# A change to a kernel

A Trainium2 kernel in raw Bass for eight cores. Each change is traced through the code before it is run; then its result is given, and at the end why.

## The inputs

From the reference program:

~~~python
D_MODEL = 2048
BATCH = 4
SEQ = 2048
DEPTH = 1
N_META = 16
D_MIX = D_MODEL
D_LRU = D_MIX // 2
D_CONF = D_MIX - D_LRU
LRU_HEADS = 16
LRU_HEAD_DIM = D_LRU // LRU_HEADS
LRU_CONV_WIDTH = 4
CONF_KERNEL = 31
LRU_C = 8.0
EPS = 1e-6
IN_COLS = 2 * D_LRU + 3 * D_CONF
def setup_inputs(seed: int = 0) -> dict:
    key = jax.random.key(seed)
    ks = jax.random.split(key, 24)
    f32 = jnp.float32
    n = lambda k, shape, s: jax.random.normal(k, shape, f32) * s
    x = n(ks[0], (BATCH, SEQ, D_MODEL), 1.0)
    meta_tokens = n(ks[1], (N_META, D_MODEL), 1.0)
    pre_norm_w = 1.0 + n(ks[2], (DEPTH, D_MODEL), 0.02)
    post_norm_w = 1.0 + n(ks[3], (DEPTH, D_MODEL), 0.02)
    w_in = n(ks[4], (DEPTH, D_MODEL, IN_COLS), D_MODEL ** -0.5)
    b_in = n(ks[5], (DEPTH, IN_COLS), 0.01)
    lru_conv_w = n(ks[6], (DEPTH, LRU_CONV_WIDTH, D_LRU), LRU_CONV_WIDTH ** -0.5)
    lru_conv_b = n(ks[7], (DEPTH, D_LRU), 0.01)
    w_gate_a = n(ks[8], (DEPTH, LRU_HEADS, LRU_HEAD_DIM, LRU_HEAD_DIM), LRU_HEAD_DIM ** -0.5)
    b_gate_a = n(ks[9], (DEPTH, D_LRU), 0.01)
    w_gate_x = n(ks[10], (DEPTH, LRU_HEADS, LRU_HEAD_DIM, LRU_HEAD_DIM), LRU_HEAD_DIM ** -0.5)
    b_gate_x = n(ks[11], (DEPTH, D_LRU), 0.01)
    a_c = jax.random.uniform(ks[12], (DEPTH, D_LRU), f32, 0.9, 0.999)
    a0 = a_c ** (1.0 / LRU_C)
    lru_lambda = jnp.log(a0) - jnp.log1p(-a0)
    conf_dw_w = n(ks[13], (DEPTH, CONF_KERNEL, D_CONF), CONF_KERNEL ** -0.5)
    conf_dw_b = n(ks[14], (DEPTH, D_CONF), 0.01)
    conf_ln_w = 1.0 + n(ks[15], (DEPTH, D_CONF), 0.02)
    conf_ln_b = n(ks[16], (DEPTH, D_CONF), 0.01)
    conf_pw_w = n(ks[17], (DEPTH, D_CONF, D_CONF), D_CONF ** -0.5)
    conf_pw_b = n(ks[18], (DEPTH, D_CONF), 0.01)
    w_out = n(ks[19], (DEPTH, D_MIX, D_MODEL), D_MIX ** -0.5)
    return {
        "x": x, "meta_tokens": meta_tokens,
        "pre_norm_w": pre_norm_w, "post_norm_w": post_norm_w,
        "w_in": w_in, "b_in": b_in,
        "lru_conv_w": lru_conv_w, "lru_conv_b": lru_conv_b,
        "w_gate_a": w_gate_a, "b_gate_a": b_gate_a,
        "w_gate_x": w_gate_x, "b_gate_x": b_gate_x,
        "lru_lambda": lru_lambda,
        "conf_dw_w": conf_dw_w, "conf_dw_b": conf_dw_b,
        "conf_ln_w": conf_ln_w, "conf_ln_b": conf_ln_b,
        "conf_pw_w": conf_pw_w, "conf_pw_b": conf_pw_b,
        "w_out": w_out,
    }
~~~

## The kernel

This version passes the check below. Parts that the changes do not touch are left out, as marked.

~~~python
import contextlib
import numpy as np
import concourse.bass as bass
import concourse.mybir as mybir
from concourse.bass_utils import run_bass_kernel_spmd
F32 = mybir.dt.float32
BF16 = mybir.dt.bfloat16
I32 = mybir.dt.int32
ALU = mybir.AluOpType
AF = mybir.ActivationFunctionType
AX = mybir.AxisListType
D = 2048
DC = 1024
# ... lines 14 to 16 left out
KT = 16
NWIN = 6
NQ = 8
PT = [(0, 348), (348, 346), (694, 346)]
OT = [(0, 512), (512, 512)]
GC_BANK = [0, 1, 2, 5]
# ... lines 23 to 34 stand in the diff
).split()
# ... lines 36 to 42 stand in the diff
    return (1, h) if j == 2 else (j - 1, h)
def u_bank(j, h):
    if j < 2:
        return {(0, 0): 0, (1, 0): 2, (0, 1): 4, (1, 1): 0}[(j, h)]
    return 0 if h == 1 else 2
def chain_n(own, j, t):
    return 5 * j + (3 if own else 0) + t + 1
CHAIN = []
for _s in range(9):
    if _s > 0:
        CHAIN += [("cv", True, _s - 1, 0), ("cv", True, _s - 1, 1), ("r", True, _s - 1, 0), ("i", True, _s - 1, 0),
                  ("r", True, _s - 1, 1), ("i", True, _s - 1, 1)]
    if _s < 8:
        CHAIN += [("cv", False, _s, 0), ("cv", False, _s, 1), ("cv", False, _s, 2), ("r", False, _s, 0),
# ... lines 57 to 67 stand in the diff
    if n < 0:
        return {-3: (S.a_ub, u_n(7, 1)), -2: (S.v_v, u_n(7, 1)), -1: (S.a_ub, u_n(7, 0))}[n]
    j, i = n // 7, n % 7
    if i < 3:
        return S.v_xp, 3 * j + i + 1
    if i < 5:
        return S.a_g, 2 * j + i - 2
    return S.v_xo, 2 * j + i - 4
def win_q(kind, j):
    return {"ub": 2 * j, "ua": 2 * j + 1, "x": 16 + 2 * j, "g": 17 + 2 * j, "gc": 32 + j}[kind]
WIN_COL = ([c for j in range(8) for c in (24 + j, 16 + j)] + [c for j in range(8) for c in (j, 8 + j)]
           + list(range(32, 40)))
def win_free(S, q):
    if q < 16:
        return (S.t_ubh if q % 2 == 0 else S.t_uah), q // 2 + 1
    if q < 32:
        return (S.t_xo if q % 2 == 0 else S.t_g), 2 * ((q - 16) // 2) + 2
    return S.t_gc, 2 * (q - 32) + 2
def build_program():
    nc = bass.Bass("TRN2", target_bir_lowering=False)
    def din(name, shape):
        return nc.dram_tensor(name, list(shape), F32, kind="ExternalInput").ap()
# ... lines 90 to 94 left out
    pw_d = din("pw_w", (DC, DC))
# ... lines 96 to 101 left out
    out_d = nc.dram_tensor("out", [TO, D], F32, kind="ExternalOutput").ap()
    vd_d = nc.dram_tensor("vd", [DC, NQ, 132], BF16, kind="Internal").ap()
# ... lines 104 to 120 left out
    with stack:
        S = Sems()
# ... lines 123 to 128 left out
        def place(name, dims, dt, off=None):
            n = int(np.prod(dims)) * (2 if dt == BF16 else 4)
            if off is None:
                off = at[0]
                at[0] = off + (n + 31) // 32 * 32
            assert off % 4 == 0 and off + n <= SB_BYTES, (name, off, n)
            t = nc.alloc_sbuf_tensor_at(name, [128] + list(dims), dt, offset=base + off)
            return t.ap()
        vecs = place("vecs", (512,), F32)
        ident = place("ident", (128,), BF16)
        onesblk = place("onesblk", (128,), BF16)
        MU = place("mu", (128,), F32)
        MSQ = place("msq", (128,), F32)
        RSTD = place("rstd", (128,), F32)
        cb0 = at[0]
        CB = [place("cb%d" % i, (512,), BF16) for i in range(2)]
        C2B = [place("c2b%d" % i, (512,), BF16) for i in range(2)]
        iota_i = place("iota_i", (128,), I32, cb0)
        iota_b = place("iota_b", (128,), I32, cb0 + 512)
        iota_f = place("iota_f", (128,), F32, cb0 + 1024)
        iota_g = place("iota_g", (128,), F32, cb0 + 1536)
        iota_h = place("iota_h", (128,), F32, cb0 + 2048)
        row1 = place("row1", (128,), F32, cb0 + 2560)
        wg0 = at[0]
        wga = place("wga", (8, 128), BF16)
# ... lines 154 to 159 left out
        HNT = place("hnt", (KT, TO), BF16)
        hntp0 = at[0]
        HNTP = place("hntp", (KT, TP), BF16)
        win0 = at[0]
        WIN = [place("win%d" % i, (KT, 128), BF16) for i in range(NWIN)]
# ... lines 165 to 177 left out
        XL = [place("xl%d" % i, (2080,), BF16) for i in range(2)]
# ... lines 179 to 196 left out
        PW = [place("pw%d" % i, (DC,), BF16, hntp0 + 16384 + i * 2048) for i in range(8)]
        ST = place("st", (8, NQ, 128), BF16, dg0)
        TT = [place("tt0", (NQ, 8, 16), BF16, dg0 + 16384), place("tt1", (NQ, 8, 16), BF16, to0 + 12288)]
        WHOME = ([wx0, cb0, dg40, dg40 + 4096, wg0]
                 + [win0 + (win_q("gc", m) % NWIN) * 4096 for m in range(2, 7)] + [cv0 + m * 4096 for m in range(6)])
        XE = [place("xe%d" % i, (D,), F32, hnt0 + i * 16384) for i in range(2)]
        OUTT = [place("outt%d" % i, (D,), F32, hnt0 + 8192 + i * 16384) for i in range(2)]
        NPOST = place("npost", (D,), F32, tp0)
        JK2 = place("jk2", (512,), BF16, to0 + 8192)
        WOUT = [place("wout%d" % i, (D,), BF16, WHOME[i]) for i in range(16)]
        PSB = [nc.alloc_psum_tensor("ps%d" % b, [128, 512], F32).ap() for b in range(8)]
        PST = [PSB[b].bitcast(BF16).rearrange("p (a b) -> p a b", a=8) for b in range(8)]
# ... lines 209 to 218 left out
        ORS = [vcol("osq", 7 * i + 6) for i in range(8)]
# ... lines 220 to 225 left out
        d_xe = [S.d_xe0, S.d_xe1]
        d_out = [S.d_out0, S.d_out1]
# ... lines 228 to 231 left out
        TB = 6
# ... lines 233 to 241 left out
        def _(e):
            def transposes(i):
# ... lines 244 to 250 left out
                for k in range(KT):
                    ins = e.transpose(out=PST[TB + k // 8][:, k % 8, 0:n],
# ... lines 253 to 256 left out
            def proj(q, out, rhs, k0=0, k1=KT):
                for k in range(k0, k1):
                    ins = e.matmul(out, lhsT=WIN[q % NWIN][:, k, :], rhs=rhs(k), start=(k == 0), stop=(k == KT - 1))
                return ins
            def glu_part(kind, j, i, n=1):
                e.wait_ge(S.a_tr, i + n)
                e.wait_ge(S.v_tr, i + n)
                h, o = i // 4, 128 * (i % 4)
                if i == 4 and j == 1:
                    e.wait_ge(S.a_ub if kind == "ub" else S.v_v, u_n(0, 0))
                q = win_q(kind, j)
                win_wait(q)
                ins = proj(q, PSB[u_bank(j, h) + (kind == "ua")][:, o:o + 128 * n],
                           lambda k: HNT[:, k, 128 * i:128 * (i + n)])
                if (i + n) % 4 == 0:
                    ins.then_inc(S.t_ub if kind == "ub" else S.t_ua, 1)
            def ub(j, h):
                e.wait_ge(S.a_ub, u_n(*u_before(j, h)))
                win_wait(win_q("ub", j))
                proj(win_q("ub", j), PSB[u_bank(j, h)], lambda k: HNT[:, k, 512 * h:512 * h + 512]).then_inc(S.t_ub, 1)
            def ua(j, h):
                e.wait_ge(S.v_v, u_n(*u_before(j, h)))
                win_wait(win_q("ua", j))
                proj(win_q("ua", j), PSB[u_bank(j, h) + 1], lambda k: HNT[:, k, 512 * h:512 * h + 512]).then_inc(S.t_ua, 1)
            def halo(j):
                e.wait_ge(S.a_tr, 9)
                e.wait_ge(S.v_tr, 9)
                if j > 0:
                    e.wait_ge(S.a_ubh, j)
                else:
                    e.wait_ge(S.a_ub, u_n(0, 1))
                proj(win_q("ub", j), PSB[4][:, 0:32], lambda k: HNTP[:, k, 1008:1040]).then_inc(S.t_ubh, 1)
                if j > 0:
                    e.wait_ge(S.v_vh, j)
                else:
                    e.wait_ge(S.v_v, u_n(0, 1))
                proj(win_q("ua", j), PSB[5][:, 0:32], lambda k: HNTP[:, k, 1008:1040]).then_inc(S.t_uah, 1)
            e.wait_ge(S.d_npre, 16)
            e.wait_ge(S.v_row, 1)
            for b in range(4):
                e.matmul(PSB[b], lhsT=row1[0:1, :], rhs=NROW[0:1, 512 * b:512 * b + 512], start=True,
                         stop=True).then_inc(S.t_np, 1)
            transposes(0)
            glu_part("ub", 0, 0)
            glu_part("ua", 0, 0)
            transposes(1)
            glu_part("ub", 0, 1)
            glu_part("ua", 0, 1)
            glu_part("ub", 1, 0, 2)
            transposes(2)
            glu_part("ub", 0, 2)
            glu_part("ua", 0, 2)
            transposes(3)
            glu_part("ub", 1, 2)
            glu_part("ua", 1, 0, 3)
# ... lines 312 to 317 stand in the diff
            halo(0)
# ... lines 319 to 326 stand in the diff
                ua(j, 1)
                if T_AT[j][1] is not None:
                    transposes(T_AT[j][1])
                halo(j)
            def slot_bank(n):
                sem, v = slot_free(S, n - 3)
                e.wait_ge(sem, v)
                return PSB[n % 3]
            def xp(j, t, k0=0, k1=KT):
                c0, n = PT[t]
                g = 7 * j + t
                bank = slot_bank(g) if k0 == 0 else PSB[g % 3]
                win_wait(win_q("x", j))
                ins = proj(win_q("x", j), bank[:, 0:n], lambda k: HNTP[:, k, c0:c0 + n], k0, k1)
                if k1 == KT:
                    ins.then_inc(S.t_xp, 1)
            def gate_g(j, h):
                bank = slot_bank(7 * j + 3 + h)
                win_wait(win_q("g", j))
                proj(win_q("g", j), bank, lambda k: HNT[:, k, 512 * h:512 * h + 512]).then_inc(S.t_g, 1)
            def xo(j, h, k0, k1):
                g = 7 * j + 5 + h
                bank = slot_bank(g) if k0 == 0 else PSB[g % 3]
                ins = proj(win_q("x", j), bank, lambda k: HNT[:, k, 512 * h:512 * h + 512], k0, k1)
                if k1 == KT:
                    ins.then_inc(S.t_xo, 1)
            def conv4(own, j, t):
# ... lines 354 to 357 left out
                if own:
                    e.wait_ge(S.v_xo, 2 * j + 2)
# ... lines 360 to 363 left out
                b = PSB[chain_bank("cv", own, j, t)]
                for k in range(4):
                    ins = e.matmul(b[:, 0:n], lhsT=dg4[:, j * 4 + k, :], rhs=XL[j % 2][:, o + k:o + k + n],
                                   start=(k == 0), stop=(k == 3))
                ins.then_inc(S.t_cv, 1)
            def gates(own, j, t):
                t0, n = (OT if own else PT)[t]
                xcb = XCBO if own else XCBP
                e.wait_ge(S.p_xcb, chain_n(own, j, t))
                sem, v = chain_free(S, "r", own, j, t)
                e.wait_ge(sem, v)
                e.matmul(PSB[chain_bank("r", own, j, t)][:, 0:n], lhsT=wga[:, j, :], rhs=xcb[:, t0:t0 + n],
                         start=True, stop=True).then_inc(S.t_ga, 1)
                sem, v = chain_free(S, "i", own, j, t)
                e.wait_ge(sem, v)
                e.matmul(PSB[chain_bank("i", own, j, t)][:, 0:n], lhsT=wgx[:, j, :], rhs=xcb[:, t0:t0 + n],
                         start=True, stop=True).then_inc(S.t_gx, 1)
            def conv31(g4):
                e.wait_ge(d_dg[g4 % 2], 16 * (g4 // 2 + 1))
                e.wait_ge(d_vp[g4 // 4], 128)
                if g4 == 0:
                    e.wait_ge(S.v_vh, 8)
                else:
                    e.wait_ge(S.v_c, g4)
                for i in range(4):
                    for m in range(5):
                        ins = e.matmul(PSB[5][:, 128 * i:128 * i + 128],
                                       lhsT=DG[g4 % 2][:, 40 * i + 8 * m:40 * i + 8 * m + 8, :].rearrange("p a b -> p (a b)"),
                                       rhs=VP[:, 4 * g4 + i, 4 - m:132 - m], start=(m == 0), stop=(m == 4))
                ins.then_inc(S.t_c31, 1)
            def stats(g4):
                e.wait_ge(S.a_cb, g4 + 1)
                for i in range(4):
                    ins = e.matmul(PSB[6][:, 0:128], lhsT=onesblk, rhs=CB[g4 % 2][:, 128 * i:128 * i + 128],
                                   start=(g4 == 0 and i == 0), stop=(g4 == 15 and i == 3))
# ... lines 399 to 406 stand in the diff
            e.wait_ge(S.d_dg4, 16)
            e.wait_ge(S.v_xlz, 2)
            e.wait_ge(S.d_wga, 16)
            e.wait_ge(S.d_wgx, 16)
            for j in range(8):
# ... lines 412 to 434 left out
                xo(j, 1, 8, KT)
                gates(False, j, 2)
                stats(2 * j)
                conv31(2 * j + 1)
            def turn_tokens(a):
# ... lines 440 to 446 stand in the diff
                ins.then_inc(S.t_t1, 1)
            def turn_channels(a):
                e.wait_ge(S.v_t1, a + 1)
                if a == 0:
                    e.wait_ge(S.a_r, 40)
                    e.wait_ge(S.a_i, 40)
                if a >= 2:
                    e.wait_ge(S.v_t2, a - 1)
                for q in range(NQ):
                    ins = e.transpose(out=PST[3 + a % 2][:, q, :], in_=TT[a % 2][:, q, :, :].rearrange("n g c -> n (g c)"),
                                      identity=ident)
                ins.then_inc(S.t_t2, 1)
            for m in range(16):
# ... lines 460 to 463 left out
                elif m == 3:
                    e.wait_ge(S.v_c, 16)
                else:
                    e.wait_ge(S.a_gc, m - 3)
                win_wait(win_q("gc", j))
                proj(win_q("gc", j), PSB[GC_BANK[m % 4]], lambda k: HNT[:, k, 512 * h:512 * h + 512]).then_inc(S.t_gc, 1)
# ... lines 470 to 473 left out
                elif m == 1:
                    gates(True, 7, 0)
                elif m == 2:
# ... lines 477 to 482 left out
            e.wait_ge(S.v_t2, 8)
            for m in range(16):
                hh, co = m // 8, m % 8
                if 4 <= m < 8:
                    e.wait_ge(S.a_gc, 9 + m)
                elif m >= 8:
                    e.wait_ge(S.v_pw, m - 7)
                for ci in range(8):
                    ins = e.matmul(PSB[PW_BANK[m % 8]], lhsT=PW[ci][:, co * 128:(co + 1) * 128],
                                   rhs=ST[:, ci, 4 * hh:4 * hh + 4, :].rearrange("p a b -> p (a b)"), start=(ci == 0), stop=(ci == 7))
                ins.then_inc(S.t_pw, 1)
            e.wait_ge(S.v_yl, 8)
            e.wait_ge(S.v_pw, 16)
            def outproj(i, dsl, cc):
                y = YL if cc < 8 else YC
                return e.matmul(PSB[(i % 2) * 4 + dsl], lhsT=y[:, cc % 8, i * 128:(i + 1) * 128],
                                rhs=WOUT[cc][:, dsl * 512:(dsl + 1) * 512], start=(cc == 0), stop=(cc == 15))
            for cc in range(15):
                if cc % 4 == 0:
                    e.wait_ge(d_wout[cc // 4], 64)
                for dsl in range(4):
                    outproj(0, dsl, cc)
            for dsl in range(4):
                outproj(0, dsl, 15).then_inc(S.t_op, 1)
# ... lines 507 to 513 stand in the diff
        @block.scalar
        def _(e):
            def squares(i):
                e.wait_ge(d_x[i % 4], 16 * (i // 4 + 1))
                if i > 0:
                    e.wait_ge(S.a_sq, i)
                n = rows(i)
                e.activation(out=JK[0:n, :], in_=XS[i % 4][0:n, :], func=AF.Square, accum_out=SQ[i]).then_inc(S.a_sq, 1)
            def root(i):
                e.wait_ge(S.v_sd, i + 1)
                e.activation(out=SD[i], in_=SD[i], func=AF.Sqrt).then_inc(S.a_sd, 1)
            def copy_t(i):
                e.wait_ge(S.t_tr, i + 1)
                dst, n = tr_dst(i, 0)
                e.activation(out=dst, in_=PST[TB][:, :, 0:n], func=AF.Copy).then_inc(S.a_tr, 1)
            def sigmoid_b(j, h):
                e.wait_ge(S.t_ub, u_n(j, h))
                if j >= 2:
                    e.wait_ge(S.v_v, u_n(j - 2, h))
                e.activation(out=SG[j % 2][:, 32 + 512 * h:544 + 512 * h], in_=PSB[u_bank(j, h)], func=AF.Sigmoid,
                             bias=vcol("b_in", 24 + j)).then_inc(S.a_ub, 1)
            def sigmoid_h(j):
                e.wait_ge(S.t_ubh, j + 1)
                if j >= 2:
                    e.wait_ge(S.v_vh, j - 1)
                e.activation(out=SG[j % 2][:, 0:32], in_=PSB[4][:, 0:32], func=AF.Sigmoid,
                             bias=vcol("b_in", 24 + j)).then_inc(S.a_ubh, 1)
            e.wait_ge(S.v_one, 1)
# ... lines 542 to 548 left out
            sigmoid_b(0, 0)
            sigmoid_b(1, 0)
            for i in range(6, 9):
                squares(i)
                copy_t(i - 1)
# ... lines 554 to 559 stand in the diff
            sigmoid_h(0)
# ... lines 561 to 567 stand in the diff
            copy_t(9)
            sigmoid_h(2)
            root(11)
            root(12)
            for j in (3, 4):
                sigmoid_b(j, 0)
                squares(13 + 2 * (j - 3))
                sigmoid_b(j, 1)
# ... lines 576 to 581 left out
            sigmoid_b(5, 0)
            sigmoid_b(5, 1)
# ... lines 584 to 586 left out
            sigmoid_b(6, 0)
            sigmoid_b(6, 1)
            copy_t(16)
            sigmoid_h(6)
            sigmoid_b(7, 0)
            sigmoid_b(7, 1)
            sigmoid_h(7)
            e.activation(out=vcol("tmp", 0, 8), in_=vcol("lam", 0, 8), func=AF.Exp, scale=-1.0).then_inc(S.a_lam, 1)
            e.wait_ge(S.a_lam, 1)
            e.activation(out=vcol("tmp", 0, 8), in_=vcol("tmp", 0, 8), func=AF.Ln, bias=vcol("one")).then_inc(S.a_lam, 1)
            def gate_r(own, j, t):
# ... lines 598 to 603 left out
                e.wait_ge(S.t_ga, chain_n(own, j, t))
                e.activation(out=(RO if own else RP)[:, t0:t0 + n], in_=PSB[chain_bank("r", own, j, t)][:, 0:n],
                             func=AF.Tanh, bias=vcol("hga", j), scale=0.5).then_inc(S.a_r, 1)
            def gate_i(own, j, t):
# ... lines 608 to 610 left out
                e.wait_ge(S.t_gx, chain_n(own, j, t))
                e.activation(out=(IO if own else IP)[:, t0:t0 + n], in_=PSB[chain_bank("i", own, j, t)][:, 0:n],
                             func=AF.Tanh, bias=vcol("hgx", j), scale=0.5).then_inc(S.a_i, 1)
            def decay(own, j):
# ... lines 615 to 617 left out
                e.wait_ge(S.a_r, last)
                e.activation(out=x, in_=r, func=AF.Exp, scale=vcol("cexp", j), bias=vcol("cexp", j)).then_inc(S.a_m2, 1)
                e.activation(out=r, in_=r, func=AF.Exp, scale=vcol("ch", j), bias=vcol("ch", j)).then_inc(S.a_a, 1)
            def mult(own, j):
                x = XO if own else XP
                e.wait_ge(S.a_m2, 2 * j + (2 if own else 1))
                e.activation(out=x, in_=x, func=AF.Sqrt, bias=vcol("qtr"), scale=-0.25).then_inc(S.a_m, 1)
            def silu_g(j, h):
                e.wait_ge(S.t_g, 2 * j + h + 1)
                e.activation(out=YL[:, j, 512 * h:512 * h + 512], in_=PSB[(7 * j + 3 + h) % 3], func=AF.Silu,
                             bias=vcol("b_in", 8 + j)).then_inc(S.a_g, 1)
            def casts(g4):
                e.wait_ge(S.v_c, g4 + 1)
                if g4 >= 2:
                    e.wait_ge(S.t_sq, g4 - 1)
                src = C[:, 4 * g4:4 * g4 + 4, :]
                e.activation(out=CB[g4 % 2].rearrange("p (a b) -> p a b", a=4), in_=src, func=AF.Copy).then_inc(S.a_cb, 1)
                e.activation(out=C2B[g4 % 2].rearrange("p (a b) -> p a b", a=4), in_=src, func=AF.Square).then_inc(S.a_c2, 1)
            e.wait_ge(S.v_set, 12)
            e.wait_ge(S.v_hb, 17)
            for j in range(8):
                if j > 0:
                    casts(2 * j - 1)
                    decay(False, j - 1)
                    gate_r(True, j - 1, 0)
                    gate_i(True, j - 1, 0)
# ... lines 644 to 647 left out
                if j > 0:
                    mult(False, j - 1)
                    mult(True, j - 1)
# ... lines 651 to 658 left out
            def silu_gc(m):
                j, h = m // 2, m % 2
                e.wait_ge(S.t_gc, m + 1)
                e.activation(out=YC[:, j, 512 * h:512 * h + 512], in_=PSB[GC_BANK[m % 4]], func=AF.Silu,
                             bias=vcol("b_in", 32 + j)).then_inc(S.a_gc, 1)
# ... lines 664 to 670 left out
            e.wait_ge(S.v_var, 1)
            e.activation(out=MSQ, in_=MSQ, func=AF.Ln, bias=vcol("eps")).then_inc(S.a_ln, 1)
            e.wait_ge(S.a_ln, 1)
            e.activation(out=RSTD, in_=MSQ, func=AF.Exp, scale=-0.5).then_inc(S.a_rstd, 1)
            def silu_s(a):
                e.wait_ge(S.v_cn, a + 1)
                for g in range(8 * a, 8 * a + 8):
                    e.activation(out=SP_[:, g, :], in_=C[:, g, :], func=AF.Silu, bias=vcol("lnbP", g),
                                 scale=vcol("lnwP", g)).then_inc(S.a_s, 1)
# ... lines 680 to 686 left out
            mult(False, 7)
            mult(True, 7)
# ... lines 689 to 702 left out
        def _(e):
# ... lines 704 to 724 left out
            def prep(i):
                e.wait_ge(S.a_sq, i + 1)
                e.tensor_scalar(out=SD[i], in0=SQ[i], scalar1=1.0 / D, scalar2=EPS, op0=ALU.mult,
                                op1=ALU.add).then_inc(S.v_sd, 1)
            def scale(i):
                n = rows(i)
                e.wait_ge(S.a_sd, i + 1)
                e.reciprocal(out=RS[i], in_=SD[i]).then_inc(S.v_rs, 1)
                if i >= 3:
                    e.wait_ge(S.t_tr, i - 2)
                e.wait_ge(S.v_rs, i + 1)
                e.scalar_tensor_tensor(out=HNB[i % 3][0:n, :], in0=XS[i % 4][0:n, :], scalar=RS[i], in1=NPRE[0:n, :],
                                       op0=ALU.mult, op1=ALU.mult).then_inc(S.v_hb, 1)
            def copy_t(i):
                e.wait_ge(S.t_tr, i + 1)
                dst, n = tr_dst(i, 8)
                e.tensor_copy(out=dst, in_=PST[TB + 1][:, :, 0:n]).then_inc(S.v_tr, 1)
            def glu(j, h):
                e.wait_ge(S.t_ua, u_n(j, h))
                e.wait_ge(S.a_ub, u_n(j, h))
                if j >= 3:
                    e.wait_ge(d_vd[j % 3], 16 * (j // 3))
                e.scalar_tensor_tensor(out=V[j % 3][:, 4 * h:4 * h + 4, 4:132],
                                       in0=PSB[u_bank(j, h) + 1].rearrange("p (q n) -> p q n", q=4),
                                       scalar=vcol("b_in", 16 + j),
                                       in1=SG[j % 2][:, 32 + 512 * h:544 + 512 * h].rearrange("p (q n) -> p q n", q=4),
                                       op0=ALU.add, op1=ALU.mult).then_inc(S.v_v, 1)
            def glu_h(j):
                e.wait_ge(S.t_uah, j + 1)
                e.wait_ge(S.a_ubh, j + 1)
                if j >= 3:
                    e.wait_ge(d_vd[j % 3], 16 * (j // 3))
                e.scalar_tensor_tensor(out=V[j % 3][:, :, 0:4], in0=PSB[5][:, 0:32].rearrange("p (n q) -> p q n", q=8),
                                       scalar=vcol("b_in", 16 + j),
                                       in1=SG[j % 2][:, 0:32].rearrange("p (n q) -> p q n", q=8),
                                       op0=ALU.add, op1=ALU.mult).then_inc(S.v_vh, 1)
                e.wait_ge(S.v_vh, j + 1)
                e.tensor_scalar(out=V[j % 3][:, :, 0:2], in0=V[j % 3][:, :, 0:2], scalar1=vcol("flag"), scalar2=None,
                                op0=ALU.mult).then_inc(S.v_vfix, 1)
            for b in range(4):
                e.wait_ge(S.t_np, b + 1)
                e.tensor_copy(out=NPRE[:, 512 * b:512 * b + 512], in_=PSB[b]).then_inc(S.v_np, 1)
            e.wait_ge(S.v_np, 4)
# ... lines 768 to 771 left out
                copy_t(i - 1)
                scale(i)
            glu(0, 0)
            glu(1, 0)
            for i in range(6, 9):
# ... lines 777 to 782 stand in the diff
            e.wait_ge(S.d_flag, 16)
            glu_h(0)
            glu_h(1)
            prep(9)
# ... lines 787 to 793 stand in the diff
            glu(2, 1)
            glu_h(2)
            scale(11)
            scale(12)
            for j in (3, 4):
                i = 13 + 2 * (j - 3)
                glu(j, 0)
                prep(i)
                copy_t(10 + 2 * (j - 3))
                glu(j, 1)
# ... lines 804 to 808 left out
            glu(5, 0)
            copy_t(14)
            glu(5, 1)
            copy_t(15)
            glu_h(5)
            glu(6, 0)
            copy_t(16)
            glu(6, 1)
            glu_h(6)
            e.memset(XL[0][:, 0:4], 0.0).then_inc(S.v_xlz, 1)
            e.memset(XL[1][:, 0:4], 0.0).then_inc(S.v_xlz, 1)
            glu(7, 0)
            glu(7, 1)
            glu_h(7)
            e.wait_ge(S.a_lam, 2)
            e.tensor_scalar(out=vcol("cexp", 0, 8), in0=vcol("tmp", 0, 8), scalar1=-8.0, scalar2=None,
                            op0=ALU.mult).then_inc(S.v_set, 1)
            e.tensor_scalar(out=vcol("ch", 0, 8), in0=vcol("tmp", 0, 8), scalar1=-4.0, scalar2=None,
                            op0=ALU.mult).then_inc(S.v_set, 1)
            def evac_xp(j, t):
                c0, n = PT[t]
                e.wait_ge(S.t_xp, 3 * j + t + 1)
                if j >= 2 and t == 0:
                    e.wait_ge(S.t_cv, chain_n(True, j - 2, 1))
                e.tensor_scalar(out=XL[j % 2][:, 3 + c0:3 + c0 + n], in0=PSB[(7 * j + t) % 3][:, 0:n],
                                scalar1=vcol("b_in", j), scalar2=None, op0=ALU.add).then_inc(S.v_xp, 1)
                if t == 2:
                    e.wait_ge(S.v_xp, 3 * j + t + 1)
                    e.tensor_scalar(out=XL[j % 2][:, 1024:1027], in0=XL[j % 2][:, 1024:1027], scalar1=vcol("flag"),
                                    scalar2=None, op0=ALU.mult).then_inc(S.v_xfix, 1)
            def evac_xo(j, h):
                e.wait_ge(S.t_xo, 2 * j + h + 1)
                nat = XL[j % 2][:, 3 + TP:3 + TP + TO].rearrange("p (n q) -> p n q", q=NQ)
                e.tensor_scalar(out=nat[:, :, 4 * h:4 * h + 4],
                                in0=PSB[(7 * j + 5 + h) % 3].rearrange("p (q n) -> p n q", q=4),
                                scalar1=vcol("b_in", j), scalar2=None, op0=ALU.add).then_inc(S.v_xo, 1)
            def evac_xc(own, j, t):
                t0, n = (OT if own else PT)[t]
                e.wait_ge(S.t_cv, chain_n(own, j, t))
                if own and t == 0 and j > 0:
                    e.wait_ge(S.v_u, 2 * j)
                if not own and t == 0 and j > 0:
                    e.wait_ge(S.v_u, 2 * j - 1)
                e.tensor_scalar(out=(XO if own else XP)[:, t0:t0 + n], in0=PSB[chain_bank("cv", own, j, t)][:, 0:n],
                                scalar1=vcol("lcb", j), scalar2=None, op0=ALU.add).then_inc(S.v_xc, 1)
            def gate_in(own, j, t):
# ... lines 855 to 858 left out
                e.scalar_tensor_tensor(out=i[:, t0:t0 + n], in0=i[:, t0:t0 + n], scalar=1.0, in1=x[:, t0:t0 + n],
                                       op0=ALU.add, op1=ALU.mult).then_inc(S.v_i, 1)
            def inject(own, j):
                i, x = (IO, XO) if own else (IP, XP)
                e.wait_ge(S.a_m, 2 * j + (2 if own else 1))
                e.wait_ge(S.v_i, chain_n(own, j, 1 if own else 2))
                e.tensor_tensor(out=i, in0=i, in1=x, op=ALU.mult).then_inc(S.v_u, 1)
            def scan_p(j):
                e.wait_ge(S.v_u, 2 * j + 1)
                e.wait_ge(S.a_a, 2 * j + 1)
                e.tensor_tensor_scan(out=IP[:, 0:1024], data0=RP[:, 0:1024], data1=IP[:, 0:1024], initial=0.0,
                                     op0=ALU.mult, op1=ALU.add).then_inc(S.v_hin, 1)
                e.wait_ge(S.v_hin, 3 * j + 1)
                e.tensor_scalar(out=vcol("hin", j), in0=IP[:, 1023:1024], scalar1=vcol("flag"), scalar2=None,
                                op0=ALU.mult).then_inc(S.v_hin, 1)
                e.wait_ge(S.v_hin, 3 * j + 2)
                e.tensor_tensor_scan(out=IP[:, 1024:TP], data0=RP[:, 1024:TP], data1=IP[:, 1024:TP],
                                     initial=vcol("hin", j), op0=ALU.mult, op1=ALU.add).then_inc(S.v_hin, 1)
                e.wait_ge(S.v_hin, 3 * j + 3)
                e.tensor_copy(out=vcol("hst", j), in_=IP[:, TP - 1:TP]).then_inc(S.v_hst, 1)
            def scan_o(j):
                e.wait_ge(S.v_u, 2 * j + 2)
                e.wait_ge(S.a_a, 2 * j + 2)
                e.wait_ge(S.v_hst, j + 1)
                e.tensor_tensor_scan(out=IO, data0=RO, data1=IO, initial=vcol("hst", j), op0=ALU.mult,
                                     op1=ALU.add).then_inc(S.v_scan, 1)
            def y_lru(j):
                e.wait_ge(S.v_scan, j + 1)
                e.wait_ge(S.a_g, 2 * j + 2)
                y = YL[:, j, :].rearrange("p (q n) -> p q n", q=NQ)
                e.tensor_tensor(out=y, in0=IO.rearrange("p (n q) -> p q n", q=NQ), in1=y, op=ALU.mult).then_inc(S.v_yl, 1)
            def evac_c(g4):
                e.wait_ge(S.t_c31, g4 + 1)
                if g4 == 0:
                    e.wait_ge(S.d_vd0, 48)
                    e.wait_ge(S.d_vd1, 48)
                    e.wait_ge(S.d_vd2, 32)
                e.tensor_tensor(out=C[:, 4 * g4:4 * g4 + 4, :], in0=PSB[5].rearrange("p (a b) -> p a b", a=4),
                                in1=vcol("cdbP", 4 * g4, 4).unsqueeze(2).broadcast_to([128, 4, 128]),
                                op=ALU.add).then_inc(S.v_c, 1)
            for j in range(8):
# ... lines 900 to 902 left out
                if j > 0:
                    evac_xc(True, j - 1, 0)
                    evac_xc(True, j - 1, 1)
                evac_xp(j, 1)
                if j > 0:
                    gate_in(True, j - 1, 0)
                evac_xp(j, 2)
# ... lines 910 to 918 stand in the diff
                evac_xc(False, j, 2)
                if j > 0:
                    inject(True, j - 1)
                evac_xo(j, 0)
                if j > 0:
# ... lines 924 to 930 left out
            evac_c(15)
            evac_xc(True, 7, 0)
            evac_xc(True, 7, 1)
            e.wait_ge(S.t_sq, 16)
            e.tensor_scalar(out=MU, in0=PSB[6][:, 0:128], scalar1=1.0 / DC, scalar2=None, op0=ALU.mult).then_inc(S.v_mu, 1)
# ... lines 936 to 942 stand in the diff
                    e.wait_ge(S.a_c2, 16)
                cc = C[:, 8 * a:8 * a + 8, :]
                e.tensor_tensor(out=cc, in0=cc, in1=MU.unsqueeze(1).broadcast_to([128, 8, 128]),
                                op=ALU.subtract).then_inc(S.v_sub, 1)
            def norm(a):
                e.wait_ge(S.a_rstd, 1)
                e.wait_ge(S.v_sub, a + 1)
                cc = C[:, 8 * a:8 * a + 8, :]
                e.tensor_tensor(out=cc, in0=cc, in1=RSTD.unsqueeze(1).broadcast_to([128, 8, 128]),
                                op=ALU.mult).then_inc(S.v_cn, 1)
# ... lines 953 to 963 left out
            def evac_t1(a):
                e.wait_ge(S.t_t1, a + 1)
                if a >= 2:
                    e.wait_ge(S.t_t2, a - 1)
                e.tensor_copy(out=TT[a % 2].rearrange("n q g c -> n g q c"),
                              in_=PST[6 + a % 2].rearrange("n g (q c) -> n g q c", q=NQ)).then_inc(S.v_t1, 1)
            def evac_t2(a):
                e.wait_ge(S.t_t2, a + 1)
                e.tensor_copy(out=ST[:, a, :, :], in_=PST[3 + a % 2]).then_inc(S.v_t2, 1)
# ... lines 973 to 982 left out
            for m in range(16):
                hh, co = m // 8, m % 8
                e.wait_ge(S.t_pw, m + 1)
                e.wait_ge(S.a_gc, 16)
# ... lines 987 to 1003 stand in the diff
                e.tensor_scalar(out=OSD[i], in0=OTOT[i], scalar1=1.0 / D, scalar2=EPS, op0=ALU.mult,
                                op1=ALU.add).then_inc(S.v_sd2, 1)
# ... lines 1006 to 1021 stand in the diff
                if q >= NWIN:
                    sem, v = win_free(S, q - NWIN)
                    e.wait_ge(sem, v)
                e.dma_start(out=WIN[q % NWIN], in_=win_d[WIN_COL[q]]).then_inc(d_win[q % NWIN], 16)
            def load_wout(cc):
                e.dma_start(out=WOUT[cc], in_=wout_d[cc * 128:(cc + 1) * 128, :]).then_inc(d_wout[cc // 4], 16)
            def cast_xc(own, j, t):
                t0, n = (OT if own else PT)[t]
                e.wait_ge(S.v_xc, chain_n(own, j, t))
                e.tensor_copy(out=(XCBO if own else XCBP)[:, t0:t0 + n],
                              in_=(XO if own else XP)[:, t0:t0 + n]).then_inc(S.p_xcb, 1)
            def taps(g4):
                if g4 >= 2:
                    e.wait_ge(S.t_c31, g4 - 1)
                e.dma_start(out=DG[g4 % 2], in_=taps_d[g4].rearrange("p (a b) -> p a b", b=16)).then_inc(d_dg[g4 % 2], 16)
            e.iota(iota_i, pattern=[[1, 128]], base=0, channel_multiplier=-1).then_inc(S.p_iota, 1)
            e.iota(iota_b, pattern=[[16, 8], [0, 16]], base=0, channel_multiplier=-1).then_inc(S.p_iota, 1)
            e.wait_ge(S.d_vecs, 16)
            load_win(0)
            e.wait_ge(S.d_x0, 16)
# ... lines 1042 to 1047 left out
            e.dma_start(out=wga, in_=wga_d).then_inc(S.d_wga, 16)
            e.dma_start(out=wgx, in_=wgx_d).then_inc(S.d_wgx, 16)
            e.dma_start(out=dg4, in_=dg4_d).then_inc(S.d_dg4, 16)
# ... lines 1051 to 1053 left out
            e.wait_ge(S.a_sq, 17)
# ... lines 1055 to 1074 left out
            e.wait_ge(S.t_xp, 24)
# ... lines 1076 to 1081 left out
            e.wait_ge(S.t_sq, 16)
            load_wout(1)
            e.wait_ge(S.t_cv, 40)
            load_wout(2)
            load_wout(3)
            e.wait_ge(S.t_gx, 40)
            load_wout(4)
            e.wait_ge(S.t_gc, 6)
            load_wout(5)
            for m in range(4):
                e.wait_ge(S.t_gc, 2 * (3 + m) + 2)
                load_wout(6 + m)
                if m < 3:
# ... lines 1095 to 1107 stand in the diff
                if i >= 4:
                    e.wait_ge(S.a_sq, i - 3)
                    e.wait_ge(S.v_hb, i - 3)
                if 2 <= i < 8:
                    e.wait_ge(d_x[(i - 2) % 4], 16 * ((i - 2) // 4 + 1))
                e.dma_start(out=XS[i % 4][0:rows(i), :], in_=x_src(i)).then_inc(d_x[i % 4], 16)
            def ship_v(j):
                e.wait_ge(S.v_v, u_n(j, 1))
                e.wait_ge(S.v_vfix, j + 1)
                e.dma_start(out=vd_d[128 * j:128 * j + 128], in_=V[j % 3]).then_inc(d_vd[j % 3], 16)
            def fetch_v(pair):
                for j in (2 * pair, 2 * pair + 1):
                    e.wait_ge(d_vd[j % 3], 16 * (j // 3 + 1))
                for q in range(NQ):
                    e.dma_start(out=VP[16 * q:16 * q + 16, 16 * pair:16 * pair + 16, :],
                                in_=vd_q[q, :, 16 * pair:16 * pair + 16, :]).then_inc(d_vp[pair], 16)
            e.dma_start(out=vecs[:, 0:NVEC], in_=vec_d[:, 0:NVEC]).then_inc(S.d_vecs, 16)
            e.dma_start(out=NROW[0:1, :], in_=npre_d).then_inc(S.d_npre, 16)
            load_x(0)
            load_x(1)
            e.dma_start(out=vcol("flag"), in_=flag_d).then_inc(S.d_flag, 16)
            for i in range(2, 13):
                load_x(i)
            ship_v(0)
# ... lines 1132 to 1141 stand in the diff
            ship_v(5)
            fetch_v(2)
            ship_v(6)
            ship_v(7)
            fetch_v(3)
            e.wait_ge(S.d_wout3, 64)
            e.wait_ge(S.v_hst, 8)
            e.dma_start(out=NPOST, in_=npost_d).then_inc(S.d_npost, 16)
            e.wait_ge(S.t_gc, 16)
            for i in range(2):
                e.dma_start(out=XE[i], in_=xo_q[i]).then_inc(d_xe[i], 16)
# ... lines 1153 to 1162 stand in the diff
            e.wait_ge(S.d_out0, 256)
            e.wait_ge(S.d_out1, 256)
    return nc
_CACHE = {}
def _layout(inp):
# ... lines 1168 to 1242 left out
~~~

## The check

Each version is built for the chip and then run in the instruction-level simulator with its race detector on. The run must end, and the outputs must be finite and agree with the reference within bounds. A version can fail by a data race, a semaphore race, a deadlock, NaN or inf, wrong values, a read of memory that it has not written, or a refusal by the build. The simulator fills memory that was never written with NaN and refuses most reads of bytes that still belong to an earlier tile. The race detector takes semaphore waits and drains, with what follows from them, as order. Queue order serves between TensorE's matmuls and transposes, except in the row-tile case below; on another engine it does not order a compute instruction's write after an earlier compute instruction's read, whatever the distance. It also counts as data races, when nothing orders them, two engines on one PSUM bank and 32-partition quadrant, reads included; two matmuls from different row tiles of one tiling mode into one bank and quadrant; and two Pool instructions in which different Q7 cores both read or both write the same 16 partitions, the cores being counted from each operand's start partition. A wait on an engine's compute instruction covers its earlier compute instructions. Most reads of SBUF or PSUM bytes last written under another tensor's name are refused, padding included.

## Change 1, to the kernel above

~~~diff
--- before.py
+++ after.py
@@ -23,12 +23,12 @@
 PW_BANK = [3, 4, 6, 7, 0, 1, 2, 5]
 NT = 17
 SEMS = (
-    "t_t1 t_t2 v_t1 v_t2 v_one d_vd2 v_xo d_dg4 d_wout0 d_wout1 d_wout2 d_wout3 d_dg0 d_dg1 t_np v_np v_row d_x0 d_x1 d_x2 d_x3 d_vecs d_flag d_npre d_wga d_wgx "
+    "v_on t_t1 t_t2 v_t1 v_t2 v_one d_vd2 v_xo d_dg4 d_wout0 d_wout1 d_wout2 d_wout3 d_dg0 d_dg1 t_np v_np v_row d_x0 d_x1 d_x2 d_x3 d_vecs d_flag d_npre d_wga d_wgx "
     "d_win0 d_win1 d_win2 d_win3 d_win4 d_win5 d_pw d_npost d_xe0 d_xe1 d_out0 d_out1 "
     "d_vd0 d_vd1 d_vp0 d_vp1 d_vp2 d_vp3 "
-    "p_iota p_xcb p_res "
+    "p_iota p_xcb "
     "v_set v_sd v_rs v_hb v_tr v_v v_vh v_vfix v_xp v_xfix v_xc v_i v_u v_hin v_hst v_scan v_yl v_c "
-    "v_mu v_msq v_var v_sub v_cn v_pw v_tot v_sd2 v_rs2 v_ot v_res v_xlz "
+    "v_mu v_msq v_var v_sub v_cn v_pw v_tot v_sd2 v_rs2 v_res v_xlz "
     "a_lam a_sq a_sd a_tr a_ub a_ubh a_r a_i a_m2 a_a a_m a_g a_gc a_cb a_c2 a_ln a_rstd a_s "
     "a_osq a_sd2 "
     "t_tr t_ub t_ua t_ubh t_uah t_xp t_xo t_g t_gc t_cv t_ga t_gx t_c31 t_mean t_sq t_pw t_op"
@@ -36,7 +36,7 @@
 class Sems:
     pass
 def u_n(j, h):
-    return {(0, 0): 1, (1, 0): 2, (0, 1): 3, (1, 1): 4}[(j, h)] if j < 2 else 2 * j + h + 1
+    return {(0, 0): 1, (1, 0): 2, (2, 0): 3, (0, 1): 4, (1, 1): 5}.get((j, h), 2 * j + h + 1)
 def u_before(j, h):
     if j < 2:
         return (0, 0) if (j, h) == (1, 1) else None
@@ -57,11 +57,11 @@
                   ("i", False, _s, 0), ("r", False, _s, 1), ("i", False, _s, 1), ("r", False, _s, 2),
                   ("i", False, _s, 2)]
 def chain_bank(kind, own, j, t):
-    return 3 + CHAIN.index((kind, own, j, t)) % 2
+    return (3, 4, 7)[CHAIN.index((kind, own, j, t)) % 3]
 def chain_free(S, kind, own, j, t):
-    m = CHAIN.index((kind, own, j, t)) - 2
+    m = CHAIN.index((kind, own, j, t)) - 3
     if m < 0:
-        return (S.v_v, u_n(7, 0)) if m == -2 else (S.a_ubh, 8)
+        return {-3: (S.v_v, u_n(7, 0)), -2: (S.a_ubh, 8), -1: (S.v_tr, 17)}[m]
     k2, o2, j2, t2 = CHAIN[m]
     return {"cv": S.v_xc, "r": S.a_r, "i": S.a_i}[k2], chain_n(o2, j2, t2)
 def slot_free(S, n):
@@ -312,6 +312,10 @@
             for i in range(3, 8):
                 glu_part("ub", 0, i)
                 glu_part("ua", 0, i)
+                if i == 5:
+                    ub(2, 0)
+                elif i == 6:
+                    ua(2, 0)
                 transposes(i + 1)
                 glu_part("ub", 1, i)
                 glu_part("ua", 1, i)
@@ -319,8 +323,9 @@
             halo(1)
             T_AT = {2: (9, None), 3: (10, 11), 4: (12, 13), 5: (14, 15), 6: (16, None), 7: (None, None)}
             for j in range(2, 8):
-                ub(j, 0)
-                ua(j, 0)
+                if j > 2:
+                    ub(j, 0)
+                    ua(j, 0)
                 ub(j, 1)
                 if T_AT[j][0] is not None:
                     transposes(T_AT[j][0])
@@ -399,8 +404,8 @@
                 ins.then_inc(S.t_mean, 1)
                 e.wait_ge(S.a_c2, g4 + 1)
                 for i in range(4):
-                    ins = e.matmul(PSB[7][:, 0:128], lhsT=onesblk, rhs=C2B[g4 % 2][:, 128 * i:128 * i + 128],
-                                   start=(g4 == 0 and i == 0), stop=(g4 == 15 and i == 3))
+                    ins = e.matmul(PSB[6][:, 128:256], lhsT=onesblk, rhs=C2B[g4 % 2][:, 128 * i:128 * i + 128],
+                                   start=False, stop=(g4 == 15 and i == 3))
                 ins.then_inc(S.t_sq, 1)
             e.wait_ge(S.a_tr, 17)
             e.wait_ge(S.v_tr, 17)
@@ -440,7 +445,10 @@
                 e.wait_ge(S.a_s, 8 * a + 8)
                 if a == 0:
                     e.wait_ge(S.v_var, 1)
-                if a >= 2:
+                elif a == 1:
+                    e.wait_ge(S.a_r, 40)
+                    e.wait_ge(S.a_i, 40)
+                else:
                     e.wait_ge(S.v_t1, a - 1)
                 for g in range(8):
                     ins = e.transpose(out=PST[6 + a % 2][:, g, :], in_=SP_[:, 8 * a + g, :], identity=ident)
@@ -507,7 +515,8 @@
             for i in range(1, 8):
                 for dsl in range(4):
                     if i >= 2:
-                        e.wait_ge(S.v_ot, 4 * (i - 2) + dsl + 1)
+                        e.wait_ge(S.v_on, 4 * (i - 2) + dsl + 1)
+                        e.wait_ge(S.a_osq, 4 * (i - 2) + dsl + 1)
                     for cc in range(15):
                         outproj(i, dsl, cc)
                     outproj(i, dsl, 15).then_inc(S.t_op, 1)
@@ -554,6 +563,7 @@
                 root(i)
             squares(9)
             squares(10)
+            sigmoid_b(2, 0)
             sigmoid_b(0, 1)
             sigmoid_b(1, 1)
             copy_t(8)
@@ -561,7 +571,6 @@
             sigmoid_h(1)
             root(9)
             root(10)
-            sigmoid_b(2, 0)
             squares(11)
             squares(12)
             sigmoid_b(2, 1)
@@ -777,6 +786,7 @@
                 prep(i)
                 copy_t(i - 1)
                 scale(i)
+            glu(2, 0)
             glu(0, 1)
             glu(1, 1)
             copy_t(8)
@@ -787,7 +797,6 @@
             prep(10)
             scale(9)
             scale(10)
-            glu(2, 0)
             prep(11)
             prep(12)
             copy_t(9)
@@ -910,9 +919,9 @@
                 if j > 0:
                     gate_in(True, j - 1, 1)
                 evac_c(2 * j)
+                evac_xc(False, j, 0)
                 if j > 0:
                     inject(False, j - 1)
-                evac_xc(False, j, 0)
                 evac_xc(False, j, 1)
                 if j > 0:
                     scan_p(j - 1)
@@ -936,7 +945,7 @@
             e.wait_ge(S.v_mu, 1)
             e.tensor_tensor(out=MSQ, in0=MU, in1=MU, op=ALU.mult).then_inc(S.v_msq, 1)
             e.wait_ge(S.v_msq, 1)
-            e.scalar_tensor_tensor(out=MSQ, in0=PSB[7][:, 0:128], scalar=1.0 / DC, in1=MSQ, op0=ALU.mult,
+            e.scalar_tensor_tensor(out=MSQ, in0=PSB[6][:, 128:256], scalar=1.0 / DC, in1=MSQ, op0=ALU.mult,
                                    op1=ALU.subtract).then_inc(S.v_var, 1)
             def centre(a):
                 if a == 0:
@@ -987,17 +996,23 @@
                 y = YC[:, co, 512 * hh:512 * hh + 512]
                 e.scalar_tensor_tensor(out=y, in0=PSB[PW_BANK[m % 8]], scalar=vcol("pwb", co), in1=y, op0=ALU.add,
                                        op1=ALU.mult).then_inc(S.v_pw, 1)
-            def out_slice(i, dsl):
+            def weigh(i, dsl):
                 sl = slice(512 * dsl, 512 * dsl + 512)
-                e.scalar_tensor_tensor(out=OUTT[i % 2][:, sl], in0=PSB[(i % 2) * 4 + dsl], scalar=ORS[i],
-                                       in1=NPOST[:, sl], op0=ALU.mult, op1=ALU.mult).then_inc(S.v_ot, 1)
-            def add_slice(i, dsl):
+                e.wait_ge(S.t_op, 4 * i + dsl + 1)
+                if i == 0 and dsl == 0:
+                    e.wait_ge(S.d_npost, 16)
+                if i >= 2 and dsl == 0:
+                    e.wait_ge(d_out[i % 2], 64 * (i // 2))
+                e.tensor_tensor(out=OUTT[i % 2][:, sl], in0=PSB[(i % 2) * 4 + dsl], in1=NPOST[:, sl],
+                                op=ALU.mult).then_inc(S.v_on, 1)
+            def finish(i, dsl):
                 sl = slice(512 * dsl, 512 * dsl + 512)
-                e.wait_ge(S.v_ot, 4 * i + dsl + 1)
-                e.wait_ge(d_xe[i % 2], 16 * (i // 2 + 1))
-                e.tensor_tensor(out=OUTT[i % 2][:, sl], in0=OUTT[i % 2][:, sl], in1=XE[i % 2][:, sl],
-                                op=ALU.add).then_inc(S.v_res, 1)
+                e.wait_ge(S.v_on, 4 * i + dsl + 1)
+                e.scalar_tensor_tensor(out=OUTT[i % 2][:, sl], in0=OUTT[i % 2][:, sl], scalar=ORS[i],
+                                       in1=XE[i % 2][:, sl], op0=ALU.mult, op1=ALU.add).then_inc(S.v_res, 1)
             for i in range(8):
+                for dsl in range(4):
+                    weigh(i, dsl)
                 e.wait_ge(S.a_osq, 4 * i + 4)
                 e.tensor_reduce(out=OTOT[i], in_=OSQ[i], axis=AX.X, op=ALU.add).then_inc(S.v_tot, 1)
                 e.wait_ge(S.v_tot, i + 1)
@@ -1006,16 +1021,9 @@
                 e.wait_ge(S.a_sd2, i + 1)
                 e.reciprocal(out=ORS[i], in_=OSD[i]).then_inc(S.v_rs2, 1)
                 e.wait_ge(S.v_rs2, i + 1)
-                if i == 0:
-                    e.wait_ge(S.d_npost, 16)
-                if i >= 2:
-                    e.wait_ge(d_out[i % 2], 64 * (i // 2))
-                out_slice(i, 0)
-                out_slice(i, 1)
-                add_slice(i, 1)
-                out_slice(i, 2)
-                out_slice(i, 3)
-                add_slice(i, 3)
+                e.wait_ge(d_xe[i % 2], 16 * (i // 2 + 1))
+                for dsl in range(4):
+                    finish(i, dsl)
         @block.gpsimd
         def _(e):
             def load_win(q):
@@ -1095,13 +1103,6 @@
                     e.wait_ge(S.t_t1, 2 * m + 2)
                     load_wout(10 + 2 * m)
                     load_wout(11 + 2 * m)
-            for i in range(8):
-                for dsl in (0, 2):
-                    sl = slice(512 * dsl, 512 * dsl + 512)
-                    e.wait_ge(S.v_ot, 4 * i + dsl + 1)
-                    e.wait_ge(d_xe[i % 2], 16 * (i // 2 + 1))
-                    e.tensor_tensor(out=OUTT[i % 2][:, sl], in0=OUTT[i % 2][:, sl], in1=XE[i % 2][:, sl],
-                                    op=ALU.add).then_inc(S.p_res, 1)
         @block.sync
         def _(e):
             def load_x(i):
@@ -1132,10 +1133,10 @@
             ship_v(1)
             load_x(13)
             load_x(14)
-            fetch_v(0)
             load_x(15)
             ship_v(2)
             load_x(16)
+            fetch_v(0)
             ship_v(3)
             fetch_v(1)
             ship_v(4)
@@ -1153,10 +1154,7 @@
             for i in range(8):
                 for dsl in range(4):
                     sl = slice(512 * dsl, 512 * dsl + 512)
-                    if dsl % 2 == 0:
-                        e.wait_ge(S.p_res, 2 * i + dsl // 2 + 1)
-                    else:
-                        e.wait_ge(S.v_res, 2 * i + dsl // 2 + 1)
+                    e.wait_ge(S.v_res, 4 * i + dsl + 1)
                     e.dma_start(out=out_q[i, :, sl], in_=OUTT[i % 2][:, sl]).then_inc(d_out[i % 2], 16)
                 if i < 6:
                     e.dma_start(out=XE[i % 2], in_=xo_q[i + 2]).then_inc(d_xe[i % 2], 16)
~~~

### Trace

1. The hunks, in order.
- SEMS: adds `v_on`; drops `p_res` and `v_ot`.
- `u_n`: (2,0) becomes 3, (0,1) 4, (1,1) 5.
- `chain_bank` / `chain_free`: two banks (3, 4) become three (3, 4, 7), lag 3.
- PE: `ub(2, 0)` at i == 5 and `ua(2, 0)` at i == 6; the later loop skips them for j = 2.
- `stats`: the square sums move from `PSB[7][:, 0:128]` to `PSB[6][:, 128:256]`, `start=False`.
- `turn_tokens`: a == 1 waits on `a_r` and `a_i` 40.
- PE output projection: waits on `v_on` and `a_osq`.
- ACT: `sigmoid_b(2, 0)` moves ahead of `sigmoid_b(0, 1)`.
- DVE: `glu(2, 0)` moves ahead of `glu(0, 1)`.
- DVE main loop: `evac_xc(False, j, 0)` moves ahead of `inject(False, j - 1)`.
- DVE: variance read from bank 6; `out_slice`/`add_slice` become `weigh`/`finish`.
- Pool: the residual adds go.
- SP: `fetch_v(0)` later; stores wait on `v_res` only.

2. Names. `v_ot` was waited on in PE, DVE and Pool, and `p_res` in SP; every printed use is removed. `v_on` is in SEMS, incremented in `weigh`, and waited on in `finish` and PE.

3. Numbering of u. PE finishes (0,0) and (1,0) at i = 3, (2,0) at i = 5 and 6, (0,1) and (1,1) at i = 7, so `t_ub` and `t_ua` give 1, 2, 3, 4, 5. ACT order is (0,0), (1,0), (2,0), (0,1), (1,1), and DVE the same. For j ≥ 2 otherwise, 2j + h + 1 gives (2,1) = 6 and (3,0) = 7. The counts agree.

4. Do banks 2 and 3 get overwritten early by (2,0)? `ub(2, 0)` waits for `a_ub` ≥ u_n(1,0) = 2 and `ua(2, 0)` for `v_v` ≥ 2, the readers of (1,0). SG[0] columns 32 to 543 are guarded by `e.wait_ge(S.v_v, u_n(j - 2, h))` = 1. HNT columns 0 to 511 are tiles 0 to 3, and PE has already waited for `a_tr` and `v_tr` 6. Closed.

5. Windows 4 and 5 for (2,0) are first fills, with no `win_free` wait. The Pool lines that load them are left out; `sigmoid_b(3, 0)` precedes `squares(13)` in passing code, so window 6 was already loaded ahead of Pool's `a_sq` 17 wait.

6. Does the early (2,0) form a cycle? ACT reaches `sigmoid_b(2, 0)` after `copy_t(7)`, which needs `transposes(7)` in the i = 6 body, after `ua(2, 0)`. Apart from its window (step 5), `ua(2, 0)` needs only `v_v` 2, from `glu(1, 0)`, printed earlier. `squares(10)` needs `load_x(10)`, hence `v_hb` 7 from `scale(6)`, ahead of `glu(2, 0)` on DVE. No cycle.

7. Chain banks. Index 0 takes bank 3 after `v_v` u_n(7,0) = 15, the reader of `ua(7, 0)`. Index 1 takes bank 4 after `a_ubh` 8. Index 2 takes bank 7 after `v_tr` 17, the last reader of `PST[TB + 1]`. From index 3 on, the entry three earlier is the bank's previous tenant. The last six entries, 114 to 119, fall on 3, 4, 7, 3, 4, 7; bank 7 ends with r(7,0) and i(7,1), both read by ACT, and `turn_tokens(1)` waits for `a_r` and `a_i` 40 before writing it. The PE lines that place `turn_tokens(1)` after the last gates are left out.

8. Statistics in bank 6. At g4 = 0, i = 0 the mean matmul has `start=True`. The Trainium skill's PSUM page says this clears the bits of the whole 2 KiB bank over the quadrants written, here all 128 partitions. The first square matmul follows on the same queue, finds clear bits in columns 128 to 255 and overwrites. No second start clears either sum. `turn_tokens(0)` writes bank 6 only after `v_var` 1, past both DVE reads.

9. The DVE reorder. `evac_xc(False, j, 0)` contains, unchanged:
`if not own and t == 0 and j > 0: e.wait_ge(S.v_u, 2 * j - 1)`.
It protects XP, which `inject` reads (`in1=x`). `v_u` is incremented in `inject` alone, on DVE. Question: which inject supplies 2j − 1?

10. By hand. At j = 0 the printed injects are all under `if j > 0`, so `v_u` is 0. At j = 1, before the change, `inject(False, 0)` made `v_u` 1 and then `evac_xc(False, 1, 0)` waited for 1. At j = 2 the count before was 2 from j = 1 (False 0, True 0), `inject(False, 1)` made 3, and the wait asked for 3. `scan_p(j)` asks for 2j + 1 and `scan_o(j)` for 2j + 2, which confirms one False and one True increment per j.

11. After the change, at j = 1 DVE runs `evac_c(2)`, then `evac_xc(False, 1, 0)` waits for `v_u` ≥ 1. The instruction that raises `v_u` to 1 is `inject(False, 0)`, printed next on the same queue, behind the wait.

12. Could another increment come first? Lines 900 to 902 and 924 to 930 are left out, but an extra inject there would shift the 2j + 1 and 2j + 2 counts that the scans and the old order rely on, and the diff adds none. No other engine increments `v_u` in printed code. VectorE's queue is strict FIFO, so the inject cannot overtake the wait. The wait is never met.

13. Spread of the stall. `v_xc` stays at 5 (three False, two True of j = 0), so Pool's cast for (False, 1, 0) never starts, PE's `gates(False, 1, 0)` waits for `p_xcb` 6, and ACT follows. Every engine stops well before the output stage.

14. The tail, briefly. `weigh` reads `PSB[(i % 2) * 4 + dsl]` on DVE after only `t_op`. Square sums of the same banks must be taken before `ORS` exists, and PE's new wait on `a_osq` marks ACT as a reader. The unchanged ACT lines are left out, yet cannot wait on the new `v_on`, and `weigh` does not wait on `a_osq`. DVE and ACT could thus read one bank together, which the check counts as a data race. It lies after the stall.

15. `fetch_v(0)` after `load_x(16)` still waits for `d_vd0` and `d_vd1` 16; `load_x(16)` needs `a_sq` and `v_hb` 13, which owe nothing to the fetch. `v_res` counts 4i + dsl + 1 match four `finish` calls per i.

16. Weighing. At least two faults stand. The `v_u` wait ahead of its own producer on one in-order queue is certain on every schedule and comes at j = 1 of the DVE main loop. The bank sharing in `weigh` comes later and would not be reached. The forecast is a deadlock.

Verdict before the run: it deadlocks (chance of passing: 3 in 100).

### Result

The version deadlocked.

~~~text
DeadlockException: Deadlock detected!
simulate(): machine quiescent with 5 timeline(s) still parked — deadlock:
  Core 0: DVE waits for an instruction of its own.
  Core 0: DVE is stuck at I-5997 (EventSemaphore, just before kernel.py:861): s_v_u (Sem159) is 0 and must be >= 1. DVE I-6001 (TensorTensor, kernel.py:874) would add 1, but comes 4 instructions after this wait, on the same engine; 15 more instructions would add to it.
  Core 0: ACT is stuck at I-5113 (EventSemaphore, just before kernel.py:614): s_v_hst (Sem161) is 0 and must be >= 1. DVE I-6012 (TensorCopy, kernel.py:887) would add 1, but comes 15 instructions after I-5997, where DVE is stuck; 7 more instructions would add to it.
  Core 0: PE is stuck at I-2140 (EventSemaphore, just before kernel.py:380): s_p_xcb (Sem146) is 5 and must be >= 6. PL I-6871 (TensorCopy, kernel.py:1039) would add 1, but comes 1 instruction after I-6870, where PL is stuck; 34 more instructions would add to it.
  Core 0: PL is stuck at I-6870 (EventSemaphore, just before kernel.py:1039): s_v_xc (Sem157) is 5 and must be >= 6. DVE I-5998 (TensorScalarPtr, kernel.py:861) would add 1, but comes 1 instruction after I-5997, where DVE is stuck; 34 more instructions would add to it.
  Core 0: SP is stuck at I-7146 (EventSemaphore, just before kernel.py:1150): s_d_wout3 (Sem112) is 0 and must be >= 64. PL I-7019 (DMACopy, kernel.py:1035) would add 16, but comes 149 instructions after I-6870, where PL is stuck; 3 more instructions would add to it.
~~~

## Why change 1 failed

Another version passed the same check. Against the failing version (the hunks that bear on the fault; 6 others are left out):

~~~diff
--- before.py
+++ after.py
@@ -919,9 +914,9 @@
                 if j > 0:
                     gate_in(True, j - 1, 1)
                 evac_c(2 * j)
+                if j > 0:
+                    inject(False, j - 1)
                 evac_xc(False, j, 0)
-                if j > 0:
-                    inject(False, j - 1)
                 evac_xc(False, j, 1)
                 if j > 0:
                     scan_p(j - 1)
@@ -998,7 +993,7 @@
                                        op1=ALU.mult).then_inc(S.v_pw, 1)
             def weigh(i, dsl):
                 sl = slice(512 * dsl, 512 * dsl + 512)
-                e.wait_ge(S.t_op, 4 * i + dsl + 1)
+                e.wait_ge(S.a_osq, 4 * i + dsl + 1)
                 if i == 0 and dsl == 0:
                     e.wait_ge(S.d_npost, 16)
                 if i >= 2 and dsl == 0:
~~~

On DVE, `evac_xc(False, j, 0)` now stands before `inject(False, j - 1)`. At j = 1 it executes `e.wait_ge(S.v_u, 2 * j - 1)`, that is `v_u` ≥ 1. Only `inject` increments `v_u` in the printed lines. At j = 0 every printed inject is under `if j > 0`, so the count is 0, and the increment to 1 belongs to `inject(False, 0)`, now queued behind the wait. The message names this pair: I-5997 waits and I-6001, four instructions later on the same engine, would add 1. The other four engines then park. `v_xc` stays 5 on Pool, `p_xcb` stays 5 on PE, ACT waits for `v_hst`, and SP waits for `d_wout3`.

The deciding rule comes from the code, the message and a skill page together: an engine's queue runs in order, so a wait cannot be met by an increment behind it on that engine. The Trainium skill's tensor engine page calls the VectorE queue strict FIFO.

The repair puts `inject(False, j - 1)` back before `evac_xc(False, j, 0)`. That is a cure, because the increment again precedes the wait. The kernel before the change had that order. A chip would hang too, by the same FIFO rule (not run).

The trace in hindsight. No step on the cause fails. Step 13's "ACT follows", put after PE's stall, is loose: the message shows ACT waiting for `v_hst` ≥ 1, which `scan_p(0)` on DVE would add behind the stuck wait, and not for PE. Steps 9 to 12 decided it: the wait for `v_u` ≥ 1 at j = 1, with its only printed producer next on the same queue. The message confirms `v_u` 0 and, from step 13, `v_xc` 5 and `p_xcb` 6 wanted. Steps 5, 7, 12 and 14 leaned on left-out lines; the message settles the doubt of step 12, since the first increment of `v_u` is I-6001, behind the wait.

The second fault, step 14's bank sharing in `weigh`, was not reached, so it is not run. The passing version does not have it: `weigh` there waits on `a_osq` in place of `t_op`.

To carry over. When a block is moved up on an in-order engine queue, list each semaphore it waits on and check at the first trip that the increment meeting that wait is not now behind it on the same queue.
